# A change to a kernel

A Trainium2 kernel in raw Bass. Each change is traced through the code before it is run; then its result is given, and at the end why.

## The inputs

From the reference program:

~~~python
D_MODEL = 1024
BATCH = 1
SEQ = 256
DEPTH = 1
HEAD_DIM = 64
S5_CH = D_MODEL // 4
S5_GROUP = 16
S5_NGROUPS = S5_CH // S5_GROUP
S5_STATE = 64
S5_DT_MIN = 1e-3
S5_DT_MAX = 1e-1
MOBA_HEADS = D_MODEL // 128
MOBA_W = MOBA_HEADS * HEAD_DIM
MOBA_BLOCK = 256
MOBA_TOPK = 3
MOBA_QCHUNK = 32
ROPE_THETA = 500000.0
ROPE_DIMS = HEAD_DIM // 4
RET_HEADS = D_MODEL // 256
RET_W = RET_HEADS * HEAD_DIM
RET_CHUNK = 128
RET_ANGLE_BASE = 10000.0
MIX_W = S5_CH + MOBA_W + RET_W
SPLIT_SIZES = (S5_CH, MOBA_W, MOBA_W, MOBA_W, RET_W, RET_W, RET_W, RET_W)
IN_W = sum(SPLIT_SIZES)
SPLIT_POINTS = tuple(sum(SPLIT_SIZES[:i + 1]) for i in range(len(SPLIT_SIZES) - 1))
PEER_KEYS = 128
PEER_EXPERTS = PEER_KEYS * PEER_KEYS
PEER_HEADS = 8
PEER_TOPK = 16
PEER_QDIM = 128
PEER_CHUNK = 128
EPS = 1e-6
kernel_name = 'hymba_s5_moba_retnet_peer'
_drawn_inputs = setup_inputs
def setup_inputs(seed: int = 0) -> dict:
    key = jax.random.key(seed)
    ks = jax.random.split(key, 24)
    L, D, f32 = DEPTH, D_MODEL, jnp.float32
    nrm = lambda k, shp, sc: jax.random.normal(k, shp, f32) * sc
    gain = lambda k, n: 1.0 + 0.02 * jax.random.normal(k, (L, n), f32)
    return {
        'x': jax.random.normal(ks[0], (BATCH, SEQ, D), f32),
        'norm1_g': gain(ks[1], D),
        'w_in': nrm(ks[2], (L, D, IN_W), D ** -0.5),
        's5_lam_re': -0.5 + nrm(ks[3], (L, S5_NGROUPS, S5_STATE), 0.01),
        's5_lam_im': math.pi * jnp.arange(S5_STATE, dtype=f32) + nrm(ks[4], (L, S5_NGROUPS, S5_STATE), 0.01),
        's5_log_dt': jax.random.uniform(ks[5], (L, S5_NGROUPS), f32, math.log(S5_DT_MIN), math.log(S5_DT_MAX)),
        's5_b_re': nrm(ks[6], (L, S5_NGROUPS, S5_STATE, S5_GROUP), (2 * S5_GROUP) ** -0.5),
        's5_b_im': nrm(ks[7], (L, S5_NGROUPS, S5_STATE, S5_GROUP), (2 * S5_GROUP) ** -0.5),
        's5_c_re': nrm(ks[8], (L, S5_NGROUPS, S5_GROUP, S5_STATE), (2 * S5_STATE) ** -0.5),
        's5_c_im': nrm(ks[9], (L, S5_NGROUPS, S5_GROUP, S5_STATE), (2 * S5_STATE) ** -0.5),
        's5_d': nrm(ks[10], (L, S5_CH), 1.0),
        's5_w_glu': nrm(ks[11], (L, S5_CH, S5_CH), S5_CH ** -0.5),
        'moba_q_g': gain(ks[12], HEAD_DIM),
        'moba_k_g': gain(ks[13], HEAD_DIM),
        'mix_out_g': gain(ks[14], MIX_W),
        'w_out': nrm(ks[15], (L, MIX_W, D), 0.5 * MIX_W ** -0.5),
        'norm2_g': gain(ks[16], D),
        'peer_w_q': nrm(ks[17], (L, D, PEER_HEADS * PEER_QDIM), D ** -0.5),
        'peer_sub_keys': nrm(ks[18], (L, PEER_HEADS, 2, PEER_KEYS, PEER_QDIM // 2), (PEER_QDIM // 2) ** -0.5),
        'peer_u': nrm(ks[19], (L, PEER_EXPERTS, D), D ** -0.5),
        'peer_v': nrm(ks[20], (L, PEER_EXPERTS, D), D ** -0.5),
    }
def setup_inputs(seed=0):
    import zlib
    import numpy as np
    out = dict(_drawn_inputs(seed))
    spreads = {}
    factors = {'norm1_g': 3.977,
     's5_lam_re': 64.0,
     's5_lam_im': 28.024,
     's5_log_dt': 32.68,
     's5_b_re': 38.528,
     's5_b_im': 39.912,
     's5_c_re': 40.104,
     's5_c_im': 40.216,
     'moba_q_g': 8.0,
     'moba_k_g': 8.0,
     'mix_out_g': 6.727,
     'norm2_g': 8.0,
     'peer_w_q': 4.113,
     'peer_sub_keys': 4.102,
     'peer_u': 4.575,
     'peer_v': 4.104}
    for name, (base, spread) in spreads.items():
        noise = np.random.default_rng([zlib.crc32(name.encode()), seed]).standard_normal(out[name].shape)
        drawn = base * np.exp(spread * noise) if base else spread * noise
        out[name] = __import__('jax').numpy.asarray(drawn.astype(out[name].dtype))
    for name, factor in factors.items():
        out[name] = (out[name] * factor).astype(out[name].dtype)
    return out
~~~

## The kernel

This version passes the check below. Parts that the changes do not touch are left out, as marked.

~~~python
from contextlib import ExitStack
import numpy as np
import concourse.bass as bass
from concourse import mybir
F32 = mybir.dt.float32
F32R = mybir.dt.float32r
U32 = mybir.dt.uint32
ALU = mybir.AluOpType
ACT = mybir.ActivationFunctionType
AX = mybir.AxisListType
P = 128
S = 256
TT = S // P
D = 1024
KC = D // P
# ... lines 16 to 18 left out
S5_T = S5_NG * S5_STATE // P
S5_C = S5_CH // P
# ... lines 21 to 23 left out
ROPE = HD // 4
# ... lines 25 to 30 left out
CHUNK = 512
W_SLOTS = 3
FRONT = 5 * KC
TAIL = FRONT + 4 * KC
# ... lines 35 to 39 left out
HALF = D // 2
# ... lines 41 to 59 left out
C_ID, C_IOTA = 0, P
C_N = P + S
ROPE_N = 2 * TT * ROPE
# ... lines 63 to 67 left out
class Chain:
    def __init__(self, eng, sem):
        self.eng, self.sem, self.n = eng, sem, 0
    def did(self, ins):
        self.n += 1
        ins.then_inc(self.sem, 1)
    def settle(self):
        self.eng.wait_ge(self.sem, self.n)
def build(nc, x, w_in, vecs, consts, rots, decay, mask, s5_b, s5_c, w_glu, w_out, w_q, keys, u_t, v, out, spill):
    with ExitStack() as ctx:
        def sb(name, shape, dt=F32):
            return ctx.enter_context(nc.sbuf_tensor(name, shape, dt))
        def sem(name):
            return ctx.enter_context(nc.semaphore(name))
        xs = sb("xs", [P, TT, D])
# ... lines 83 to 98 left out
        ps = ctx.enter_context(nc.psum_tensor("ps", [P, 8, 512], F32))
# ... lines 100 to 102 left out
        ident = con[:, C_ID:C_ID + P]
# ... lines 104 to 112 left out
        w_ring = [take(KC * CHUNK).rearrange("p (k n) -> p k n", k=KC) for _ in range(W_SLOTS)]
        hT = take(KC * S).rearrange("p (k t) -> p k t", k=KC)
        done_proj = hT.rearrange("p k t -> p (k t)")
        xn = take(TT * D).rearrange("p (t d) -> p t d", t=TT)
# ... lines 117 to 119 left out
        uT = take(S5_C * S).rearrange("p (c t) -> p c t", c=S5_C)
# ... lines 121 to 135 left out
        tables = w_ring[1].rearrange("p k n -> p (k n)")
# ... lines 137 to 143 left out
        rawf = raw[:].rearrange("p a b -> p (a b)")
        mask_s = rawf[:, 0:S]
        rope_q = rawf[:, 320:384].rearrange("p (f t d) -> p f t d", f=2, t=TT)
        both = lambda a: a.rearrange("p (f t d) -> p f t d", f=2, t=TT)
        rope, ret_turn = both(rawf[:, 256:256 + ROPE_N]), both(rawf[:, 1024:1024 + TURN_N])
        u_tok = rawf[:, 512:1024].rearrange("p (t d) -> p t d", t=TT)
        glu_s = rawf[:, 1280:1280 + S5_C * S5_CH].rearrange("p (c n) -> p c n", c=S5_C)
        bT = rawf[:, 1792:1792 + 4 * P].rearrange("p (a s) -> p a s", a=4)
        b_s = rawf[:, 2304:2304 + 512].rearrange("p (r j c) -> p r j c", r=2, j=S5_T)
        c_s = rawf[:, 2816:2816 + 512].rearrange("p (r j c) -> p r j c", r=2, j=S5_T)
        bb = rawf[:, 3328:3328 + 512].rearrange("p (r j c) -> p r j c", r=2, j=S5_T)
        c_neg = b_s
        silu_t = rawf[:, 3328:3328 + 512].rearrange("p (t d) -> p t d", t=TT)
        decay_s = acts[:]
        hj = route_t[:].rearrange("p a b -> p (a b)")
        gate_s = hj[:, 0:S5_C * S]
# ... lines 160 to 172 stand in the diff
        ang_ready, trig_ready = sem("angles_ready"), sem("trig_ready")
        turn_ready, phase_ready = sem("phase_turns_ready"), sem("phases_ready")
        bb_ready, bT_psum, bT_ready = sem("bb_ready"), sem("bT_in_psum"), sem("bT_ready")
# ... lines 176 to 178 left out
        states_ready, c_ready, y_psum, y_lin, y_ready = sem("states_ready"), sem("c_negated"), sem("y_in_psum"), sem("y_linear"), sem("y_ready")
        glu_psum, gate_ready, ya_ready = sem("glu_in_psum"), sem("glu_gate_ready"), sem("ya_ready")
# ... lines 181 to 187 left out
        pT_psum, pT_ready = sem("probs_t_in_psum"), sem("probs_t_ready")
# ... lines 189 to 209 left out
        V = nc.vector
        A = nc.scalar
# ... lines 212 to 221 left out
        ss_x, ss_2, rx, rstd = tiny(TT), tiny(4), tiny(TT), tiny(32)
        dt, expo, mag, ang, kk, s1, c1, half = (tiny(8) for _ in range(8))
        ar, ai, den, fr, fi, q1, q2, q3 = (tiny(8) for _ in range(8))
# ... lines 225 to 233 left out
        w_src = [w_in[:, 0:S5_CH]] + [w_in[:, a:a + CHUNK] for a in starts]
        w_src += [w[:, CHUNK * n:CHUNK * (n + 1)] for w in (w_out, w_q) for n in range(2)]
        W_N = len(w_src)
# ... lines 237 to 248 left out
        def _(sp):
            sp.dma_start(vec[:], vecs).then_inc(params_in, 16)
            sp.dma_start(ident, consts[:, C_ID:C_ID + P]).then_inc(con_in, 16)
            for t in range(TT):
                sp.dma_start(xs[:, t, :], x[t * P:(t + 1) * P, :]).then_inc(x_in[t], 16)
            first = w_src[0].rearrange("(k p) n -> p k n", p=P)
            sp.dma_start(w_ring[0][:, 0:4, 0:S5_CH], first[:, 0:4]).then_inc(first_in, 16)
# ... lines 256 to 264 stand in the diff
                    sp.dma_start(mask_s, mask).then_inc(consts_in, 16)
                    sp.dma_start(decay_s, decay).then_inc(consts_in, 16)
                    sp.wait_ge(u_psum, TT)
                elif 3 < n <= 8:
                    sp.wait_ge(lo_ready, KC * (n - W_SLOTS))
                elif n > 8:
                    sp.wait_ge(lo_ready, FRONT + KC * (n - W_SLOTS - 5))
                sp.dma_start(w_ring[n % W_SLOTS], w_src[n].rearrange("(k p) n -> p k n", p=P))\
                    .then_inc(w_in_sem[n % W_SLOTS], 16)
            def load_tile(weights, tile, s):
                sp.dma_start(raw[:, s, :], weights[tile]).then_inc(raw_in[s], 16)
            sp.wait_ge(ret_mix, 1)
            sp.wait_ge(moba_mix, 1)
            sp.wait_ge(s5_mix, 1)
            for s in range(UN):
                load_tile(u_t, s, s)
            sp.wait_ge(lo_ready, FRONT + 2 * KC)
            sp.dma_start(keys_s, keys).then_inc(keys_in, 16)
            def keys_turn(t, weights, nxt, store):
                for s in range(UN):
                    sp.wait_ge(lo_ready, TAIL + 8 * t + 2 * s + 2)
                    load_tile(weights, nxt + s, s)
                    if store and s % 2:
                        sp.wait_ge(act_ready, UN * t + s + 1)
                        sp.dma_start(spill[2 * t + s // 2], acts[:, s - 1:s + 1, :].rearrange("p a t -> p (a t)"))\
                            .then_inc(spilled[s // 2], 16)
            with sp.Fori(0, TURNS - 1) as t:
                keys_turn(t, u_t, UN * t + UN, True)
            keys_turn(TURNS - 1, v, NT - UN, False)
            for b in range(2):
                sp.wait_ge(spilled[b], 16 * (TURNS - 1))
            with sp.Fori(0, TURNS - 1) as t:
                for s in range(UN):
                    if s % 2:
                        sp.wait_ge(product_done, UN * t + s + 1)
                        sp.dma_start(acts[:, s - 1:s + 1, :].rearrange("p a t -> p (a t)"), spill[2 * t + s // 2])\
                            .then_inc(acts_in[s // 2], 16)
                    sp.wait_ge(v_lo_ready, 8 * t + 2 * s + 2)
                    load_tile(v, UN * t + s, s)
            for n in range(2 * TT):
                sp.wait_ge(sum_ready, n + 1)
                h, t = n // TT, n % TT
                sp.dma_start(out[t * P:(t + 1) * P, h * HALF:(h + 1) * HALF],
                             xs[:, t, h * HALF:(h + 1) * HALF]).then_inc(stored, 16)
            sp.wait_ge(stored, 16 * 2 * TT)
        @block.tensor
        def _(pe):
            def transpose_rows(src, loaded=None):
                for t in range(TT):
                    if loaded:
                        pe.wait_ge(loaded[t], 16)
                    for k in range(KC):
                        mm = pe.transpose(ps[:, k // 2, (k % 2) * S + t * P:(k % 2) * S + (t + 1) * P],
                                          src[:, t, k * P:(k + 1) * P], ident)
                        if t == TT - 1 and k % 2:
                            mm.then_inc(t_psum, 1)
            def keep_warm(operand, bank, n):
                for _ in range(n):
                    pe.matmul(ps[:, bank, 0:P], operand, operand, start=True, stop=True)
            def drive(n):
                for r in range(2):
                    for jj in range(2):
                        j = 2 * (n % 2) + jj
                        mm = pe.matmul(ps[:, 6 + jj, r * S:(r + 1) * S], bT[32 * j:32 * j + 32, r * 2 + n // 2, :],
                                       uT[32 * j:32 * j + 32, n // 2, :], start=True, stop=True)
# ... lines 330 to 337 left out
            pe.wait_ge(zeros_ready, 1)
            keep_warm(mv[:, 0, 0:P], 7, 9)
            pe.wait_ge(con_in, 16)
            transpose_rows(xs, x_in)
            for k in range(KC):
                if k == 0:
                    pe.wait_ge(first_in, 16)
                if k == 4:
                    pe.wait_ge(w_in_sem[0], 16)
                pe.wait_ge(full_act if k < 4 else full_dve, k % 4 + 1)
                for t in range(TT):
                    mm = pe.matmul(ps[:, 4 + 3 * t, 0:S5_CH], hT[:, k, t * P:(t + 1) * P], w_ring[0][:, k, 0:S5_CH],
# ... lines 350 to 352 left out
            def by_slices(n, ks):
                for k in ks:
                    m = KC * (n - 1) + k
                    if n == 1:
# ... lines 357 to 363 stand in the diff
                    if k == 0 and n == 4:
                        pe.wait_ge(proj_ready, 4)
                    if k == 0 and n == 5:
                        pe.wait_ge(ret_rot_ready, 1)
                    pe.wait_ge(lo_ready, m + 1)
                    for t in range(TT):
                        r = slice(t * P, (t + 1) * P)
                        mm = halves_product(ps[:, 2 * ((n - 1) % 2) + t, :],
                                            [(h_hi[:, k, r], h_lo[:, k, r], w_hi[:, m % 4, :], w_lo[:, m % 4, :])],
                                            k == 0, k == KC - 1)
                    mm.then_inc(half_used, 1)
            def turn_heads(a):
# ... lines 376 to 378 left out
                for h in range(4):
                    for t in range(TT):
                        mm = pe.transpose(ps[:, 4 + h // 2, (h % 2) * S + t * P:(h % 2) * S + (t + 1) * P],
                                          qk[:, t, a * MW + h * P:a * MW + (h + 1) * P], ident)
                mm.then_inc(rotT_psum, 1)
            def late_scores(i):
# ... lines 385 to 388 left out
                for h in (2 * i, 2 * i + 1):
                    for o_ in range(2):
                        r = slice(HD * o_, HD * (o_ + 1))
# ... lines 392 to 413 stand in the diff
            pe.wait_ge(turn_ready, 2)
            drive(1)
            by_slices(2, range(6, KC))
            turn_heads(0)
            by_slices(3, range(0, 6))
            pe.wait_ge(states_ready, 2)
            drive(2)
            by_slices(3, range(6, KC))
            by_slices(4, range(0, 1))
            turn_heads(1)
            by_slices(4, range(1, 3))
            late_scores(0)
            by_slices(4, range(3, 6))
            late_scores(1)
            by_slices(4, range(6, KC))
            pe.wait_ge(s_read, 2)
            for h in range(4):
                for o_ in range(2):
                    r = slice(HD * o_, HD * (o_ + 1))
                    mm = pe.matmul(ps[:, 4 + o_, h * P:(h + 1) * P], mqT[r, h, 0:P], mkT[r, h, 0:P], start=True, stop=True)
            mm.then_inc(s_psum, 1)
            by_slices(5, range(0, 3))
            pe.wait_ge(proj_ready, 6)
            for a in range(2):
                for h in range(2):
                    for t in range(TT):
                        mm = pe.transpose(ps[:, 2 + a, h * S + t * P:h * S + (t + 1) * P],
                                          ret[:, t, a * RW + h * P:a * RW + (h + 1) * P], ident)
            mm.then_inc(retT_psum, 1)
            by_slices(5, range(3, 6))
            pe.wait_ge(states_ready, 3)
            drive(3)
            by_slices(5, range(6, KC))
            def turn(bank, blocks):
                for h, src in enumerate(blocks):
                    mm = pe.transpose(ps[:, bank, h * P:(h + 1) * P], src, ident)
# ... lines 450 to 456 left out
            for h in range(2):
                for o_ in range(2):
                    r = slice(HD * o_, HD * (o_ + 1))
                    pe.matmul(ps[:, o_, h * S:(h + 1) * S], rkT[r, h, 0:P], rqT[r, h, :], start=True, stop=True)
            for h in range(2):
                for o_ in range(2):
                    r = slice(HD * o_, HD * (o_ + 1))
# ... lines 464 to 476 stand in the diff
                mm = pe.matmul(ps[:, 4, c], att0[:, g // 4, g % 4, :], mv[:, 0, c], start=True, stop=True)
            mm.then_inc(o_psum, 1)
            pe.wait_ge(c_ready, 1)
            pe.wait_ge(states_ready, 4)
            for c in range(S5_C):
# ... lines 482 to 488 left out
            for h in range(RH):
                vc = slice(2 * RW + h * HD, 2 * RW + (h + 1) * HD)
                pe.matmul(ps[:, 2, h * HD:(h + 1) * HD], rP0[:, h, 0:P], ret[:, 0, vc], start=True, stop=True)
                o1 = ps[:, 2, RW + h * HD:RW + (h + 1) * HD]
# ... lines 493 to 510 stand in the diff
                        k = MIX_ORDER[2 * pair + c]
                        mm = pe.transpose(ps[:, MIX_BANKS[pair], c * S + t * P:c * S + (t + 1) * P],
                                          ymix[:, t, k * P:(k + 1) * P], ident)
                mm.then_inc(t_psum, 1)
            def out_slices(n, places):
                for i in places:
                    k = MIX_ORDER[i]
                    if n == 0:
                        pe.wait_ge(th_ready, KC + i + 1)
                        pe.wait_ge(tl_ready, KC + i + 1)
                    pe.wait_ge(lo_ready, FRONT + KC * n + i + 1)
                    for t in range(TT):
                        r = slice(t * P, (t + 1) * P)
                        mm = halves_product(ps[:, OUT_BANKS[n][t], :],
                                            [(h_hi[:, k, r], h_lo[:, k, r], w_hi[:, i % 4, :], w_lo[:, i % 4, :])],
                                            i == 0, i == KC - 1)
# ... lines 527 to 532 stand in the diff
            transpose_mix(2)
            pe.wait_ge(ya_ready, 1)
            for t in range(TT):
# ... lines 536 to 549 stand in the diff
                        pe.wait_ge(th_ready, 2 * KC + k + 1)
                        pe.wait_ge(tl_ready, 2 * KC + k + 1)
                    pe.wait_ge(lo_ready, FRONT + KC * (2 + n) + k + 1)
                    for h in range(4):
                        c = slice(h * P, (h + 1) * P)
# ... lines 555 to 558 left out
            def key_scores(t):
                for h in range(PH):
                    for c in range(2):
                        r = slice(HD * c, HD * (c + 1))
# ... lines 563 to 565 left out
            def keys_turn(t, groups=None, first=False, first_group=False):
                for s in range(UN):
# ... lines 568 to 571 left out
                    for h in range(2):
                        pe.wait_ge(lo_ready, TAIL + 8 * t + 2 * s + h + 1)
# ... lines 574 to 625 left out
        def _(dve):
            ch = Chain(dve, dve_steps)
            did, settle = ch.did, ch.settle
# ... lines 629 to 632 left out
            def tt(out_, a, b, op):
                return V.tensor_tensor(out_, a, b, op)
            def variance(sums_, at, n, scale, eps=EPS):
                V.tensor_scalar(std[:, at:at + n], sums_, scale, eps, ALU.mult, ALU.add).then_inc(var_ready, 1)
                n_var[0] += 1
                return n_var[0]
            def rstd_of(n_th, at, n, dst):
                dve.wait_ge(std_ready, n_th)
                return V.reciprocal(dst, std[:, at:at + n])
            V.memset(mv[:, 0, 0:P], 0.0).then_inc(zeros_ready, 1)
            V.memset(quarter, float(np.pi / 2)).then_inc(zeros_ready, 1)
# ... lines 644 to 675 left out
            did(V.reciprocal(den, den))
            dve.wait_ge(sumsq_x, TT)
            x_var = variance(ss_x, 0, TT, 1.0 / D)
            for k in range(4, KC):
                dve.wait_ge(t_psum, k // 2 + 1)
# ... lines 681 to 683 left out
            def phase_turns(c, bank):
                js = slice(4 * c, 4 * c + 4)
                turns = ps[:, bank:bank + 2, :].rearrange("p b (j t) -> p b j t", j=2)
                pair = lambda a: a.rearrange("p (b j) t -> p b j t", b=2)
                now = times.unsqueeze(1).unsqueeze(1).to_broadcast([P, 2, 2, S])
                rate = phi[:, js].rearrange("p (b j) -> p b j", b=2).unsqueeze(3).to_broadcast([P, 2, 2, S])
                step(tt(turns, now, rate, ALU.mult))
                step(V.tensor_scalar(pair(xr[:, js]), turns, ROUND, None, ALU.add))
                V.scalar_tensor_tensor(pair(zb[:, js]), pair(xr[:, js]), -ROUND, turns, ALU.add, ALU.subtract)\
                    .then_inc(turn_ready, 1)
            dve.wait_ge(times_in, 16)
            phase_turns(0, 2)
# ... lines 696 to 700 left out
            settle()
# ... lines 702 to 704 left out
            did(tt(q3, ai, lr, ALU.mult))
            did(tt(kk, ar, li, ALU.mult))
            settle()
# ... lines 708 to 724 stand in the diff
            tt(bb[:, 1], bb[:, 1], t_b, ALU.add).then_inc(bb_ready, 1)
            dve.wait_ge(bb_ready, 1)
            def rotate(dst_, x_, m, cos, sin, turned, scales):
# ... lines 728 to 734 left out
                settle()
# ... lines 736 to 738 left out
                settle()
# ... lines 740 to 758 left out
            def states(n):
                js = slice(2 * n, 2 * n + 2)
                dve.wait_ge(phase_ready, 2 * (n // 2) + 2)
                dve.wait_ge(bu_psum, n + 1)
                did(tt(drive_c, zr_p, pc[:, js], ALU.mult))
                did(tt(drive_s, zr_p, pS[:, js], ALU.mult))
                settle()
                did(tt(zr_p, zi_p, pS[:, js], ALU.mult))
                settle()
                did(tt(zi_p, zi_p, pc[:, js], ALU.mult))
                settle()
                did(tt(zr_p, zr_p, drive_c, ALU.add))
                did(tt(zi_p, zi_p, drive_s, ALU.subtract))
                settle()
                for jj in range(2):
                    for z in (zr_p, zi_p):
                        did(V.tensor_tensor_scan(z[:, jj], mag[:, 2 * n + jj:2 * n + jj + 1].to_broadcast([P, S]), z[:, jj],
                                                 0.0, ALU.mult, ALU.add))
                settle()
                did(tt(xr[:, js], zi_p, pc[:, js], ALU.mult))
                did(tt(zb[:, js], zi_p, pS[:, js], ALU.mult))
                settle()
                did(tt(pc[:, js], zr_p, pc[:, js], ALU.mult))
                tt(pS[:, js], zr_p, pS[:, js], ALU.mult).then_inc(states_ready, 1)
                dve.wait_ge(states_ready, n + 1)
                settle()
            def late_scores(i):
# ... lines 786 to 794 left out
                settle()
# ... lines 796 to 798 left out
                    did(V.tensor_reduce(hmax[:, 8 + g:10 + g], att1[:, g:g + 2], AX.X, ALU.max, negate=True))
                settle()
# ... lines 801 to 811 stand in the diff
            did(tt(rope_q[:, 0], rope[:, 0], cols(V_GQK, ROPE).unsqueeze(1).to_broadcast([P, TT, ROPE]), ALU.mult))
# ... lines 813 to 818 stand in the diff
            dve.wait_ge(proj_ready, 2)
            rotate([q4[:, t, :, 0:ROPE] for t in range(TT)], psum_heads(0), half_rope, rope_q[:, 0], rope_q[:, 1], scratch(ROPE),
                   rx_t).then_inc(rot_ready, 1)
            dve.wait_ge(rot_ready, 1)
            settle()
            states(1)
# ... lines 825 to 831 left out
            settle()
# ... lines 833 to 843 left out
            settle()
# ... lines 845 to 848 left out
            settle()
# ... lines 850 to 909 left out
            step(rstd_of(o_var, 8, 16, rstd[:, 8:24]))
            step(tt(hsum, hsum, rstd[:, 8:24], ALU.mult))
# ... lines 912 to 920 left out
            V.scalar_tensor_tensor(uT[:], gate_s.rearrange("p (c t) -> p c t", c=S5_C), 1.0, uT[:], ALU.add,
# ... lines 922 to 925 left out
            step(rstd_of(a_var, 24, TT, rstd[:, 24:24 + TT]))
            for t in range(TT):
                ins = V.tensor_scalar(ymix[:, t, 0:S5_CH], ps[:, 6, t * S5_CH:(t + 1) * S5_CH], rstd[:, 24 + t:25 + t], None,
# ... lines 929 to 934 left out
            for n in range(2):
                dve.wait_ge(half_used, FRONT + KC * (n + 1))
                for t in range(TT):
                    c = slice(CHUNK * n, CHUNK * (n + 1))
                    tt(xs[:, t, c], xs[:, t, c], ps[:, OUT_BANKS[n][t], :], ALU.add).then_inc(sum2_ready, 1)
            dve.wait_ge(sumsq_2, 4)
# ... lines 941 to 947 stand in the diff
                    did(V.max(d_[:, 0:8], s_))
                settle()
# ... lines 950 to 952 left out
                settle()
                for d_, x_ in zip(dst, scratch):
                    did(V.max(d_[:, 8:16], x_))
                settle()
                for d_, w_, x_ in zip(dst, where, scratch):
                    did(V.max_index(w_[:, 8:16], d_[:, 8:16], x_))
                settle()
# ... lines 960 to 1028 left out
            def product(t, s, tile, first=False):
                if first:
                    dve.wait_ge(act_ready, NT - UN + s + 1)
                else:
                    if s % 2 == 0:
                        dve.wait_ge(acts_in[s // 2], 16 * t)
                    dve.wait_ge(half_used, TAIL + 2 * NT + 8 * t + 2 * s - 6)
# ... lines 1036 to 1041 left out
            def value_low(t, s, h):
                slot = 2 * (s % 2) + h
                dve.wait_ge(hi_ready, TAIL + 2 * NT + 8 * t + 2 * s + h + 1)
                tt(w_lo[:, slot, :], raw[:, s, h * HALF:(h + 1) * HALF], w_hi[:, slot, :].bitcast(F32),
# ... lines 1046 to 1060 left out
            for h in range(2):
                dve.wait_ge(half_used, TAIL + 4 * NT - 1 + h)
                for t in range(TT):
                    c = slice(h * HALF, (h + 1) * HALF)
                    tt(xs[:, t, c], xs[:, t, c], ps[:, 4 + 2 * h + t, :], ALU.add).then_inc(sum_ready, 1)
        @block.scalar
        def _(act):
            ch = Chain(act, act_steps)
            did, settle = ch.did, ch.settle
            n_std = [0]
            def root(n, at=0):
                n_std[0] += 1
                act.wait_ge(var_ready, n_std[0])
                A.activation(std[:, at:at + n], std[:, at:at + n], ACT.Sqrt).then_inc(std_ready, 1)
# ... lines 1075 to 1081 stand in the diff
                    A.activation(w_hi[:, m % 4, :], w_ring[n % W_SLOTS][:, k, :], ACT.Copy).then_inc(hi_ready, 1)
            def transposed_high(gain, n, order=range(KC), banks=range(4), first=0):
                for i, k in enumerate(order, first):
                    act.wait_ge(t_psum, 4 * n + i // 2 + 1)
                    A.activation(h_hi[:, k, :], ps[:, banks[i // 2], (i % 2) * S:(i % 2 + 1) * S], ACT.Copy,
                                 scale=cols(gain + k, 1)).then_inc(th_ready, 1)
            def squares_x(t):
                act.wait_ge(x_in[t], 16)
# ... lines 1090 to 1099 stand in the diff
            def full(k):
                act.wait_ge(t_psum, k // 2 + 1)
                A.activation(hT[:, k, :], ps[:, k // 2, (k % 2) * S:(k % 2 + 1) * S], ACT.Copy,
                             scale=cols(V_G1 + k, 1)).then_inc(full_act, 1)
            def rounded(ks):
                for k in ks:
                    act.wait_ge(full_act if k < 4 else full_dve, k % 4 + 1)
                    A.activation(h_hi[:, k, :], hT[:, k, :], ACT.Copy).then_inc(th_ready, 1)
            dst = [qk[:, :, 0:MW], ps[:, 4:6, :], None, ret[:, :, 2 * RW:4 * RW], mv]
            def projected(n):
                act.wait_ge(half_used, KC * (n + 1))
                for t in range(TT):
                    A.activation(dst[n][:, t, :], ps[:, 2 * (n % 2) + t, :], ACT.Copy,
                                 scale=rx[:, t:t + 1]).then_inc(proj_ready, 1)
# ... lines 1114 to 1118 left out
            def heads_back(a, d_):
                act.wait_ge(rotT_psum, a + 1)
                A.activation(d_, ps[:, 4:6, :].rearrange("p b (h t) -> p (b h) t", h=2), ACT.Copy).then_inc(rotT_ready, 1)
            def exps(places):
                for a, g in places:
                    q_at_ = 8 * (g // 8) + 2 * (g % 4) + g % 8 // 4
                    A.activation(a, a, ACT.Exp, bias=hmax[:, g:g + 1], scale=qk_rstd[:, q_at_:q_at_ + 1],
                                 accum_out=hsum[:, g:g + 1]).then_inc(exp_ready, 1)
            def late_exps(i):
                act.wait_ge(max_ready, i + 1)
                exps([(att1[:, g, :], 8 + g) for g in (2 * i, 2 * i + 1, 4 + 2 * i, 5 + 2 * i)])
            def probs_back(n, bank, d_):
                act.wait_ge(pT_psum, n + 1)
                A.activation(d_, ps[:, bank, :].rearrange("p (h k) -> p h k", h=4), ACT.Copy).then_inc(pT_ready, 1)
# ... lines 1133 to 1141 left out
            rounded(range(0, 4))
            act.wait_ge(ang_ready, 1)
            did(A.activation(s1, ang, ACT.Sin))
# ... lines 1145 to 1169 stand in the diff
            projected(1)
            square_heads(1)
            slices_high(range(19, 24))
            root(32)
            slices_high(range(24, 28))
            heads_back(1, mkT)
# ... lines 1176 to 1189 stand in the diff
            slices_high(range(39, 40))
            A.activation(spare, quarter, ACT.Gelu_apprx_tanh)
            act.wait_ge(proj_ready, 6)
            A.activation(silu_t, ret[:, :, 3 * RW:4 * RW], ACT.Tanh, scale=0.5).then_inc(silu_ready, 1)
# ... lines 1194 to 1200 left out
            slices_high(range(FRONT, FRONT + 4))
# ... lines 1202 to 1206 left out
            A.activation(uT, uT, ACT.Gelu_apprx_tanh).then_inc(y_ready, 1)
# ... lines 1208 to 1213 left out
            act.wait_ge(glu_psum, 1)
            A.activation(gate_s, ps[:, 7, :], ACT.Tanh, scale=0.5).then_inc(gate_ready, 1)
            slices_high(range(FRONT + 4, FRONT + 5))
            transposed_high(V_GM, 1, MIX_ORDER[2:6], MIX_BANKS, 2)
            slices_high(range(FRONT + 5, FRONT + 6))
# ... lines 1219 to 1223 left out
            slices_high(range(FRONT + 6, FRONT + 8))
            transposed_high(V_GM, 1, MIX_ORDER[6:8], MIX_BANKS, 6)
            slices_high(range(FRONT + 8, FRONT + 2 * KC))
            for n in range(2):
                for t in range(TT):
                    c = slice(CHUNK * n, CHUNK * (n + 1))
                    act.wait_ge(sum2_ready, TT * n + t + 1)
                    A.activation(done_proj[:, CHUNK * t:CHUNK * (t + 1)] if n == 0 else
                                 done_proj[:, 1024 + CHUNK * t:1024 + CHUNK * (t + 1)], xs[:, t, c], ACT.Square,
# ... lines 1233 to 1239 stand in the diff
            slices_high(range(FRONT + 2 * KC + 4, FRONT + 3 * KC))
            def queries(n):
                act.wait_ge(half_used, FRONT + KC * (3 + n))
                for h in range(4):
                    A.activation(pqT[:, 4 * n + h, :], ps[:, 4 * (1 - n) + h, 0:S], ACT.Copy).then_inc(pq_ready, 1)
            slices_high(range(FRONT + 3 * KC, FRONT + 3 * KC + 4))
            queries(0)
            slices_high(range(FRONT + 3 * KC + 4, TAIL))
            def key_scores(t, b):
                act.wait_ge(sc_psum, t + 1)
                A.activation(sc[:, t, b // 2, 4 * (b % 2):4 * (b % 2) + 4, :],
                             ps[:, 4 + b, :].rearrange("p (h n) -> p h n", h=4), ACT.Copy).then_inc(sc_ready, 1)
            def high(n, s, turn, halves=(0, 1)):
                act.wait_ge(raw_in[s], 16 * turn + 16)
                for h in halves:
                    act.wait_ge(half_used, TAIL + 2 * n + h - 3)
                    A.activation(w_hi[:, 2 * (s % 2) + h, :], raw[:, s, h * HALF:(h + 1) * HALF], ACT.Copy)\
                        .then_inc(hi_ready, 1)
            def keys_turn(t, groups=None, first=False, first_group=False, extra=None):
                for s in range(UN):
# ... lines 1260 to 1267 left out
                    act.wait_ge(half_used, TAIL + 2 * n + 2)
                    A.activation(acts[:, s, :], ps[:, s % 2, 0:S], ACT.Gelu_apprx_tanh).then_inc(act_ready, 1)
            def group_out(g, b):
                act.wait_ge(group_psum, g + 1)
                parts = ps[:, 4 + 2 * b:6 + 2 * b, :].rearrange("p b (t a i) -> p (b t) a i", t=2, a=2)
                A.activation(routing[:, bass.ds(g * GT, GT), :], parts[:, :, 0, :], ACT.Copy).then_inc(group_high, 1)
# ... lines 1274 to 1285 left out
            def route_rows(s):
                if s < 2:
                    act.wait_ge(route_psum, 1)
                    for t in range(TT):
                        c = slice(t * P, (t + 1) * P)
                        if s == 0:
                            A.activation(route_t[:, 0:2, c], ps[:, 4 + t, 0:2 * P].rearrange("p (a t) -> p a t", a=2),
                                         ACT.Copy).then_inc(route_ready, 1)
                        else:
                            A.activation(route_t[:, 2, c].bitcast(F32R), ps[:, 4 + t, 2 * P:3 * P],
                                         ACT.Copy).then_inc(route_ready, 1)
# ... lines 1297 to 1302 left out
            def weighted_high(t, s):
                act.wait_ge(product_done, UN * t + s + 1)
                A.activation(a_hi[:, s, :], weighted[:, s % 2, :], ACT.Copy).then_inc(wh_ready, 1)
# ... lines 1306 to 1320 left out
        def _(pool):
            G = nc.gpsimd
            ch = Chain(pool, pool_steps)
            did, settle = ch.did, ch.settle
            def slices_low(ms):
                for m in ms:
                    n, k = slice_place(m)
                    pool.wait_ge(hi_ready, m + 1)
                    G.tensor_tensor(w_lo[:, m % 4, :], w_ring[n % W_SLOTS][:, k, :],
                                    w_hi[:, m % 4, :].bitcast(F32), ALU.subtract).then_inc(lo_ready, 1)
# ... lines 1331 to 1337 stand in the diff
                        pool.wait_ge(hi_ready, TAIL + 8 * t + 2 * s + h + 1)
                        slot = 2 * (s % 2) + h
                        G.tensor_tensor(w_lo[:, slot, :], raw[:, s, h * HALF:(h + 1) * HALF],
# ... lines 1341 to 1343 left out
def host_constants():
# ... lines 1345 to 1353 left out
    rots = np.concatenate([tile(twice(f_(a), sign)) for a in (ang, rang) for f_, sign in ((np.cos, 1), (np.sin, -1))], axis=1)
# ... lines 1355 to 1360 left out
    return consts, rots, decay, mask
def layout(inputs):
# ... lines 1363 to 1378 left out
    consts, rots, decay, mask = host_constants()
# ... lines 1380 to 1401 left out
~~~

## The check

Each version is built for the chip and then run in the instruction-level simulator with its race detector on. The run must end, and the outputs must be finite and agree with the reference within bounds. A version can fail by a data race, a semaphore race, a deadlock, NaN or inf, wrong values, a read of memory that it has not written, or a refusal by the build. The simulator fills memory that was never written with NaN and refuses most reads of bytes that still belong to an earlier tile. The race detector takes semaphore waits and drains, with what follows from them, as order. Queue order serves between TensorE's matmuls and transposes, except in the row-tile case below; on another engine it does not order a compute instruction's write after an earlier compute instruction's read, whatever the distance. It also counts as data races, when nothing orders them, two engines on one PSUM bank and 32-partition quadrant, reads included; two matmuls from different row tiles of one tiling mode into one bank and quadrant; and two Pool instructions in which different Q7 cores both read or both write the same 16 partitions, the cores being counted from each operand's start partition. A wait on an engine's compute instruction covers its earlier compute instructions. Most reads of SBUF or PSUM bytes last written under another tensor's name are refused, padding included.

## Change 1, to the kernel above

~~~diff
--- before.py
+++ after.py
@@ -160,13 +160,15 @@
         drive_c, drive_s = (hj[:, 512 * i:512 * (i + 1)].rearrange("p (j t) -> p j t", j=2) for i in range(2))
         zeros_ready = sem("zeros_ready")
         first_in, times_in, u_psum = sem("first_weights_in"), sem("times_in"), sem("u_in_psum")
+        second_in, rope_in = sem("second_weights_in"), sem("rope_in")
         full_act, full_dve = sem("h_full_by_act"), sem("h_full_by_dve")
         x_in, con_in = [sem("x_in0"), sem("x_in1")], sem("identity_in")
         params_in, s5_b_in, consts_in = sem("params_in"), sem("s5_b_in"), sem("consts_in")
         w_in_sem = [sem(f"weights_in{i}") for i in range(W_SLOTS)]
         keys_in = sem("keys_in")
         dve_steps, act_steps, pool_steps = sem("dve_steps"), sem("act_steps"), sem("pool_steps")
-        sumsq_x, var_ready, std_ready, xn_ready = sem("sumsq_x"), sem("var_ready"), sem("std_ready"), sem("xn_ready")
+        sumsq_x, var_ready, std_ready, xn_ready = sem("sumsq_x"), sem("var_ready"), sem("std_ready"), sem("xn0_ready")
+        xn1_ready = sem("xn1_ready")
         rx_ready = sem("rstd_x_ready")
         t_psum, hT_ready = sem("transposes_in_psum"), sem("hT_ready")
         expo_ready, mag_ready = sem("exponent_ready"), sem("mag_ready")
@@ -256,9 +258,12 @@
             sp.dma_start(times, consts[:, C_IOTA:C_N]).then_inc(times_in, 16)
             sp.dma_start(w_ring[0][:, 4:KC, 0:S5_CH], first[:, 4:KC]).then_inc(w_in_sem[0], 16)
             sp.dma_start(rawf[:, 2304:2816], s5_b).then_inc(s5_b_in, 16)
-            for n in range(1, W_N):
+            second = w_src[1].rearrange("(k p) n -> p k n", p=P)
+            sp.dma_start(w_ring[1][:, 0:4], second[:, 0:4]).then_inc(second_in, 16)
+            sp.dma_start(w_ring[1][:, 4:KC], second[:, 4:KC]).then_inc(w_in_sem[1], 16)
+            sp.dma_start(rawf[:, 256:256 + ROPE_N], rots[:, 0:ROPE_N]).then_inc(rope_in, 16)
+            for n in range(2, W_N):
                 if n == 3:
-                    sp.dma_start(rawf[:, 256:256 + ROPE_N], rots[:, 0:ROPE_N]).then_inc(consts_in, 16)
                     sp.dma_start(rawf[:, 1024:1024 + TURN_N], rots[:, ROPE_N:ROPE_N + TURN_N]).then_inc(consts_in, 16)
                     sp.dma_start(rawf[:, 2816:3328], s5_c).then_inc(consts_in, 16)
                     sp.dma_start(glu_s, w_glu.rearrange("(c p) n -> p c n", p=P)).then_inc(consts_in, 16)
@@ -357,7 +362,7 @@
                         pe.wait_ge(th_ready, k + 1)
                         pe.wait_ge(tl_ready, k + 1)
                     if k == 0 and n == 2:
-                        pe.wait_ge(turn_ready, 1)
+                        pe.wait_ge(bb_ready, 1)
                     if k == 0 and n == 3:
                         pe.wait_ge(proj_ready, 2)
                         pe.wait_ge(rot_ready, 1)
@@ -392,22 +397,23 @@
                         mm = pe.matmul(ps[:, 4 + o_, (h % 2) * S:(h % 2 + 1) * S], mqT[r, h, P:S], mkT[r, h, :],
                                        start=True, stop=True)
                 mm.then_inc(s_psum, 1)
-            by_slices(1, range(0, 1))
             pe.wait_ge(u_tok_ready, TT)
             for c in range(S5_C):
                 for t in range(TT):
                     mm = pe.transpose(ps[:, 5, c * S + t * P:c * S + (t + 1) * P], u_tok[:, t, c * P:(c + 1) * P], ident)
             mm.then_inc(uT_psum, 1)
+            by_slices(1, range(0, 1))
             pe.wait_ge(bb_ready, 1)
             for r in range(2):
                 for c in range(S5_C):
                     mm = pe.transpose(ps[:, 6, (r * 2 + c) * P:(r * 2 + c + 1) * P],
                                       bb[:, r, 4 * c:4 * c + 4, :].rearrange("p j c -> p (j c)"), ident)
             mm.then_inc(bT_psum, 1)
-            by_slices(1, range(1, 3))
+            by_slices(1, range(1, 2))
             pe.wait_ge(u_ready, 1)
             pe.wait_ge(bT_ready, 1)
             drive(0)
+            by_slices(1, range(2, 3))
             by_slices(1, range(3, KC))
             by_slices(2, range(0, 6))
             pe.wait_ge(states_ready, 1)
@@ -464,13 +470,13 @@
                     mm = pe.matmul(ps[:, 2 + o_, h * P:(h + 1) * P], rkT[r, h, P:S], rqT[r, h, P:S], start=True, stop=True)
             mm.then_inc(rs_psum, 1)
             pe.wait_ge(exp_ready, 16)
-            pe.wait_ge(pT_ready, 2)
             for b in range(2):
+                pe.wait_ge(pT_ready, 1 + b)
                 turn(4 + b, [att0[:, b, h, :] for h in range(4)])
-            pe.wait_ge(pT_ready, 4)
             for b in range(2):
+                pe.wait_ge(pT_ready, 3 + b)
                 turn(4 + b, [att1[:, 4 * b + h, P:S] for h in range(4)])
-            pe.wait_ge(pT_ready, 6)
+            pe.wait_ge(pT_ready, 5)
             for h in range(MH):
                 g = 4 * (h % 2) + h // 2
                 c = slice(h * HD, (h + 1) * HD)
@@ -493,18 +499,13 @@
                 pe.matmul(o1, rP0[:, h, P:S], ret[:, 0, vc], start=True, stop=False)
                 mm = pe.matmul(o1, rP1[:, h, :], ret[:, 1, vc], start=False, stop=True)
             mm.then_inc(ret_o_psum, 1)
+            pe.wait_ge(pT_ready, 6)
             for h in range(MH):
                 g = 4 * (h % 2) + h // 2
                 c = slice(h * HD, (h + 1) * HD)
                 pe.matmul(ps[:, 5, c], att1[:, g, 0:P], mv[:, 0, c], start=True, stop=False)
                 mm = pe.matmul(ps[:, 5, c], att1[:, g, P:S], mv[:, 1, c], start=False, stop=True)
             mm.then_inc(o_psum, 1)
-            pe.wait_ge(y_ready, 1)
-            for m in range(S5_C):
-                for c in range(S5_C):
-                    mm = pe.matmul(ps[:, 7, m * S:(m + 1) * S], glu_s[:, c, m * P:(m + 1) * P], uT[:, c, :],
-                                   start=(c == 0), stop=(c == S5_C - 1))
-            mm.then_inc(glu_psum, 1)
             def transpose_mix(pair):
                 for t in range(TT):
                     for c in range(2):
@@ -527,6 +528,12 @@
                     mm.then_inc(half_used, 1)
             pe.wait_ge(ret_mix, 1)
             transpose_mix(0)
+            pe.wait_ge(y_ready, 1)
+            for m in range(S5_C):
+                for c in range(S5_C):
+                    mm = pe.matmul(ps[:, 7, m * S:(m + 1) * S], glu_s[:, c, m * P:(m + 1) * P], uT[:, c, :],
+                                   start=(c == 0), stop=(c == S5_C - 1))
+            mm.then_inc(glu_psum, 1)
             out_slices(0, range(0, 2))
             pe.wait_ge(moba_mix, 1)
             transpose_mix(1)
@@ -536,14 +543,21 @@
                 for c in range(S5_C):
                     mm = pe.transpose(ps[:, 6, t * S5_CH + c * P:t * S5_CH + (c + 1) * P], uT[:, c, t * P:(t + 1) * P], ident)
             mm.then_inc(yaT_psum, 1)
-            out_slices(0, range(2, 6))
+            out_slices(0, range(2, 5))
             pe.wait_ge(s5_mix, 1)
             transpose_mix(3)
-            out_slices(0, range(6, KC))
+            out_slices(0, range(5, KC))
             out_slices(1, range(KC))
-            keep_warm(ident, 3, 30)
-            pe.wait_ge(xn_ready, TT)
-            transpose_rows(xn)
+            keep_warm(ident, 4, 20)
+            for half_ in range(2):
+                pe.wait_ge(xn_ready, half_ + 1)
+                pe.wait_ge(xn1_ready, half_ + 1)
+                for k in range(4 * half_, 4 * half_ + 4):
+                    for t in range(TT):
+                        mm = pe.transpose(ps[:, k // 2, (k % 2) * S + t * P:(k % 2) * S + (t + 1) * P],
+                                          xn[:, t, k * P:(k + 1) * P], ident)
+                    if k % 2:
+                        mm.then_inc(t_psum, 1)
             for n in range(2):
                 for k in range(KC):
                     if n == 0:
@@ -708,17 +722,18 @@
             did(tt(fr, q1, q2, ALU.add))
             did(tt(fi, q3, kk, ALU.subtract))
             settle()
-            did(tt(fr, fr, den, ALU.mult))
-            did(tt(fi, fi, den, ALU.mult))
+            fr_p, fi_p = ps[:, 2, 0:8], ps[:, 2, 8:16]
+            did(tt(fr_p, fr, den, ALU.mult))
+            did(tt(fi_p, fi, den, ALU.mult))
             settle()
             dve.wait_ge(s5_b_in, 16)
             wide = lambda a: a.unsqueeze(2).to_broadcast([P, S5_T, 32])
-            t_a = hj[:, 0:256].rearrange("p (j c) -> p j c", j=S5_T)
-            t_b = hj[:, 256:512].rearrange("p (j c) -> p j c", j=S5_T)
-            did(tt(bb[:, 0], b_s[:, 0], wide(fr), ALU.mult))
-            did(tt(t_a, b_s[:, 1], wide(fi), ALU.mult))
-            did(tt(bb[:, 1], b_s[:, 1], wide(fr), ALU.mult))
-            did(tt(t_b, b_s[:, 0], wide(fi), ALU.mult))
+            t_a = ps[:, 3, 0:256].rearrange("p (j c) -> p j c", j=S5_T)
+            t_b = ps[:, 3, 256:512].rearrange("p (j c) -> p j c", j=S5_T)
+            did(tt(bb[:, 0], b_s[:, 0], wide(fr_p), ALU.mult))
+            did(tt(t_a, b_s[:, 1], wide(fi_p), ALU.mult))
+            did(tt(bb[:, 1], b_s[:, 1], wide(fr_p), ALU.mult))
+            did(tt(t_b, b_s[:, 0], wide(fi_p), ALU.mult))
             settle()
             did(tt(bb[:, 0], bb[:, 0], t_a, ALU.subtract))
             settle()
@@ -801,11 +816,7 @@
                 pick = lambda a, order: a[:, 8:16].rearrange(order, o=2)[:, :, 2 * i:2 * i + 2]
                 tt(pick(hmax, "p (o h) -> p o h"), pick(hmax, "p (o h) -> p o h"), pick(qk_rstd, "p (h o) -> p o h"),
                    ALU.mult).then_inc(max_ready, 1)
-            states(0)
-            dve.wait_ge(turn_ready, 1)
-            phase_turns(1, 6)
-            dve.wait_ge(turn_ready, S5_C)
-            dve.wait_ge(consts_in, 96)
+            dve.wait_ge(rope_in, 16)
             did(tt(cols(V_GQK + HD + ROPE, HD - ROPE), cols(V_GQK + HD + ROPE, HD - ROPE), cols(V_GQK + ROPE, HD - ROPE),
                    ALU.mult))
             half_rope = ROPE // 2
@@ -813,6 +824,12 @@
             for a, b in ((0, half_rope), (half_rope, 0)):
                 did(tt(rope_q[:, 1, :, a:a + half_rope], rope[:, 1, :, a:a + half_rope],
                        cols(V_GQK + b, half_rope).unsqueeze(1).to_broadcast([P, TT, half_rope]), ALU.mult))
+            settle()
+            states(0)
+            dve.wait_ge(turn_ready, 1)
+            phase_turns(1, 6)
+            dve.wait_ge(turn_ready, S5_C)
+            dve.wait_ge(consts_in, 80)
             head_sums(0)
             settle()
             q4, k4 = by_head(0), by_head(1)
@@ -941,7 +958,9 @@
             step(tt(ss_x, ss_2[:, 0:2], ss_2[:, 2:4], ALU.add))
             x_var = variance(ss_x, 0, TT, 1.0 / D)
             step(rstd_of(x_var, 0, TT, rstd[:, 0:TT]))
-            V.tensor_scalar(xn[:, 0, :], xs[:, 0, :], rstd[:, 0:1], None, ALU.mult).then_inc(xn_ready, 1)
+            for half_ in range(2):
+                c = slice(HALF * half_, HALF * (half_ + 1))
+                V.tensor_scalar(xn[:, 0, c], xs[:, 0, c], rstd[:, 0:1], None, ALU.mult).then_inc(xn_ready, 1)
             transposed_low(V_G2, 2)
             def best(dst, where, src, scratch):
                 for d_, s_ in zip(dst, src):
@@ -1075,7 +1094,9 @@
             def slices_high(ms):
                 for m in ms:
                     n, k = slice_place(m)
-                    if m % KC == 0:
+                    if m == 0:
+                        act.wait_ge(second_in, 16)
+                    elif m % KC == 0 or m == 4:
                         act.wait_ge(w_in_sem[n % W_SLOTS], 16 * (n // W_SLOTS + 1))
                     if m >= 4:
                         act.wait_ge(half_used, m - 3)
@@ -1090,10 +1111,12 @@
                 if t:
                     act.wait_ge(sumsq_x, t)
                 A.activation(xn[:, t, :], xs[:, t, :], ACT.Square, accum_out=ss_x[:, t:t + 1]).then_inc(sumsq_x, 1)
-            def phases(c):
+            def phase_sines(c):
                 js = slice(4 * c, 4 * c + 4)
                 act.wait_ge(turn_ready, c + 1)
                 A.activation(pS[:, js], zb[:, js], ACT.Sin, scale=-2 * PI_LOW).then_inc(phase_ready, 1)
+            def phase_cosines(c):
+                js = slice(4 * c, 4 * c + 4)
                 did(A.activation(xr[:, js], zb[:, js], ACT.Abs))
                 settle()
                 A.activation(pc[:, js], xr[:, js], ACT.Sin, bias=quarter, scale=-2 * PI_LOW).then_inc(phase_ready, 1)
@@ -1145,25 +1168,28 @@
             settle()
             A.activation(c1, half, ACT.Sin).then_inc(trig_ready, 1)
             rounded(range(4, KC))
-            slices_high(range(0, 2))
+            slices_high(range(0, 1))
             act.wait_ge(rx_ready, 1)
             act.wait_ge(u_psum, TT)
             for t in range(TT):
                 A.activation(u_tok[:, t, :], ps[:, 4 + 3 * t, 0:S5_CH], ACT.Copy,
                              scale=rx[:, t:t + 1]).then_inc(u_tok_ready, 1)
-            slices_high(range(2, 3))
-            act.wait_ge(zeros_ready, 2)
-            phases(0)
+            slices_high(range(1, 2))
             act.wait_ge(uT_psum, 1)
             A.activation(uT, ps[:, 5, :].rearrange("p (c t) -> p c t", c=S5_C), ACT.Copy).then_inc(u_ready, 1)
-            slices_high(range(3, 4))
+            slices_high(range(2, 3))
+            phase_sines(0)
             act.wait_ge(bT_psum, 1)
             A.activation(bT, ps[:, 6, :].rearrange("p (a s) -> p a s", a=4), ACT.Copy).then_inc(bT_ready, 1)
+            slices_high(range(3, 4))
+            act.wait_ge(zeros_ready, 2)
+            phase_cosines(0)
             slices_high(range(4, 11))
             projected(0)
             square_heads(0)
             slices_high(range(11, 15))
-            phases(1)
+            phase_sines(1)
+            phase_cosines(1)
             slices_high(range(15, 19))
             heads_back(0, mqT)
             act.wait_ge(rotT_ready, 1)
@@ -1176,14 +1202,15 @@
             slices_high(range(28, 32))
             late_exps(0)
             slices_high(range(32, 34))
-            late_exps(1)
             projected(3)
             slices_high(range(34, 36))
+            late_exps(1)
+            slices_high(range(36, 37))
             act.wait_ge(max_ready, 3)
             exps([(att0[:, g // 4, g % 4, :], g) for g in range(4)])
-            slices_high(range(36, 37))
+            slices_high(range(37, 38))
             exps([(att0[:, g // 4, g % 4, :], g) for g in range(4, MH)])
-            slices_high(range(37, 39))
+            slices_high(range(38, 39))
             act.wait_ge(retT_psum, 1)
             A.activation(rqT, ps[:, 2, :].rearrange("p (h t) -> p h t", h=2), ACT.Copy).then_inc(retT_ready, 1)
             A.activation(rkT, ps[:, 3, :].rearrange("p (h t) -> p h t", h=2), ACT.Copy).then_inc(retT_ready, 1)
@@ -1233,7 +1260,9 @@
                                  accum_out=ss_2[:, 2 * n + t:2 * n + t + 1]).then_inc(sumsq_2, 1)
             root(TT)
             act.wait_ge(xn_ready, 1)
-            A.activation(xn[:, 1, :], xs[:, 1, :], ACT.Copy, scale=rstd[:, 1:2]).then_inc(xn_ready, 1)
+            for half_ in range(2):
+                c = slice(HALF * half_, HALF * (half_ + 1))
+                A.activation(xn[:, 1, c], xs[:, 1, c], ACT.Copy, scale=rstd[:, 1:2]).then_inc(xn1_ready, 1)
             slices_high(range(FRONT + 2 * KC, FRONT + 2 * KC + 3))
             transposed_high(V_G2, 2)
             slices_high(range(FRONT + 2 * KC + 3, FRONT + 2 * KC + 4))
@@ -1331,7 +1360,9 @@
             for k in range(KC):
                 pool.wait_ge(th_ready, k + 1)
                 G.tensor_tensor(h_lo[:, k, :], hT[:, k, :], h_hi[:, k, :].bitcast(F32), ALU.subtract).then_inc(tl_ready, 1)
-            slices_low(range(0, TAIL))
+                if k > 4:
+                    slices_low(range(k - 5, k - 4))
+            slices_low(range(3, TAIL))
             def low(t):
                 for s in range(UN):
                     for h in range(2):
~~~

### Trace

1. The hunks, in order.
- New semaphores: `second_in`, `rope_in`, `xn1_ready`.
- SP: the load of `w_ring[1]` is split in two. The rope table moves ahead of the loop under its own semaphore, and the loop starts at n=2.
- PE: `by_slices(2)` waits `bb_ready` instead of `turn_ready`. The `u_tok` transposes (bank 5) move before slice 0, and `drive(0)` (banks 6, 7) before slice 2.
- PE: the `pT_ready` waits are split per bank; 6 moves before the bank 5 products.
- PE: the glu matmuls (bank 7) follow `transpose_mix(0)`. `out_slices(0)` splits at 5. `keep_warm` uses bank 4. The xn transposes go by halves.
- DVE: `fr_p`, `fi_p` go to bank 2, and `t_a`, `t_b` to bank 3. The rope block moves before `states(0)`. `consts_in` 96 becomes 80. xn row 0 is written in halves.
- ACT: changed weight waits, split `phases`, reordered slices and exps, xn row 1 in halves.
- Pool: `slices_low` 0 to 2 are interleaved with `h_lo`.

2. Weight split. ACT at m=0 waits `second_in` 16, which covers k=0..3. At m=4 it waits `w_in_sem[1]` ≥ 16·(1//3+1)=16, which covers k=4..7. Pool reads `w_ring[1]` only after `hi_ready` m+1, so it inherits those waits. The reload at n=4 adds the second 16 after `lo_ready` 8, so m=4 has already consumed the first. No increment can meet the wrong wait.

3. Constants. Five DMAs remain on `consts_in`: turns, `s5_c`, glu, mask, decay. 5·16=80 matches the new wait. The rope table is 64 columns, 256..319, and `rope_q` starts at 320. DVE waits `rope_in` 16 before reading the table, and the added `settle()` closes the block. The table had no gate before its DMA in the old place either, and the visible early raw slices (`b_s` 2304..) do not meet it. Any other reader of `consts_in` is in left-out lines.

4. Does the PSUM scratch collide? `phase_turns(0, 2)` writes banks 2 and 3, and its last instruction reads them with only `turn_ready`. Before `fr_p` is written, DVE runs `did(tt(q3, ...))` and `settle()`; that wait covers earlier DVE instructions, the reader included. PE next writes banks 2 and 3 in `by_slices(2)`, after `bb_ready` 1. That increment sits on the last add, which reads `t_b`; the wait also covers the `t_a` subtraction. ACT's `full` reads banks 0 and 1, and slice group 1 writes 0 and 1.

5. Operand legality there. Each product has one SBUF tensor and one PSUM tensor. The Trainium skill allows VectorE at most one tensor input from PSUM, and both the subtraction and the addition keep to that. Outputs are fp32. Shapes: `ps[:, 2, 0:8]` is [P, 8], broadcast to 8×32=256, the width of `t_a`. Each product is settled before use.

6. Is there a cycle among PE, ACT and Pool at the start? ACT runs `rounded` 0..7, high 0, `u_tok`, high 1, uT copy, high 2, sines, bT copy, high 3. Pool after k=5 waits `hi_ready` 1, which follows all the `rounded` work. After k=6 it waits 2, needing `u_psum` and `rx_ready`, neither of which needs Pool. After k=7 it waits 3, needing `uT_psum`, which PE now gives before slice 0. PE slice 0 needs `tl_ready` 1 and `lo_ready` 1; slice 1 needs 2 and 2. bT needs `bb_ready` from DVE and PE's bb transposes before slice 1; DVE's visible waits here are on ACT and SP. Slice 3 needs `hi_ready` 4, after bT. Every wait looks backwards.

7. `drive(0)` into bank 6 waits `bT_ready`. Bank 7 held the second u projection, read by ACT before `u_tok_ready` 2, which PE has awaited. `phase_cosines(0)` follows the sines, hence the `turn_ready` wait; it waits `zeros_ready` 2 for `quarter`. `states(0)` waits `phase_ready` 2, both increments from ACT in order.

8. ACT reorder. `projected(3)` waits `half_used` 32; PE's slices 30 and 31 need `hi_ready` 32, reached before `late_exps(0)`. `late_exps(1)` comes after high 35. PE needs `lo_ready` 35 for slices 32..34, and those are ahead. Slices 36 and 37 wait `half_used` 33 and 34, given before the retention transposes. `exp_ready` still counts late ones first, then att0.

9. `pT_ready`. The two first turns are in left-out lines; the old waits of 2 and 4 before two turns each, and of 6 before the products, fit banks 4 and 5 alternating. Then bank 4 needs 1, 3, 5 and bank 5 needs 2, 4, 6: exactly the new waits. The bank 4 product reads att0, returned at 3 and 4, and 5 covers that. The bank 5 product reads att1 after 6.

10. Does the glu move deadlock? PE now waits `ret_mix` before glu. ACT waits `glu_psum` at the gate, and `transposed_high(..., 2)` follows that gate. `ret_mix` must not need the gate. Printed DVE order puts the gate product after the head normalisation, but the `ret_mix` line is left out. Previously, out slices 0 and 1 preceded the `moba_mix` wait too. Nothing printed closes a cycle. Whether `MIX_BANKS[0]` leaned on the earlier `y_ready` wait depends on left-out values.

11. `out_slices(0, 2..4)` needs slices up to FRONT+4, issued by ACT before `transposed_high` and before the s5 root. Moving slice 5 later only loosens it.

12. `keep_warm(ident, 4, 20)`: would it overwrite an unread output? At `out_slices(0, 0..1)` banks 4 and 5 still hold attention outputs until `moba_mix`, so `OUT_BANKS[0]` cannot hold 4. `OUT_BANKS[1]` is left out; 6 and 7 would be free through `s5_mix` and `ya_ready`, but the line that decides is not printed. Mix data in bank 4 would be read before `th_ready` and `tl_ready` 16, awaited by PE.

13. xn halves. DVE gives `xn_ready` 1, 2; ACT waits 1, which follows rstd, and gives `xn1_ready` 1, 2. Half 0 is columns 0..511, k=0..3; half 1 is k=4..7. `t_psum` rises four times, as before. `xn_ready` 1 also covers DVE's reads of the out banks before transposes into 0..3. Separate semaphores keep each count to one engine.

14. Weighing. No fault follows from the printed lines. The riskiest new access is the scratch in banks 2 and 3, closed by `bb_ready` on the last add together with PE's wait. The residual doubt is in bank 4 of `keep_warm` and the hidden bank lists. The forecast is that it passes.

Verdict before the run: it passes the check (chance of passing: 79 in 100).

### Result

The version passed the check. It also gave the right result on a Trainium2 chip.

## Why change 1 passed

A near version failed with a semaphore race:

~~~text
SemaphoreRace: PE (I-976) waits for semaphore $124 xn_ready >= 2, which can be met by DVE (I-2735) (incremented it to 1), DVE (I-2736) (incremented it to 2) and also by DVE (I-2735) (incremented it to 1), Activation (I-3833) (incremented it to 3), Activation (I-3834) (incremented it to 4): on hardware the wait may pass after either.
~~~

From that version to this one:

~~~diff
--- before.py
+++ after.py
@@ -168,5 +168,6 @@
         keys_in = sem("keys_in")
         dve_steps, act_steps, pool_steps = sem("dve_steps"), sem("act_steps"), sem("pool_steps")
-        sumsq_x, var_ready, std_ready, xn_ready = sem("sumsq_x"), sem("var_ready"), sem("std_ready"), sem("xn_ready")
+        sumsq_x, var_ready, std_ready, xn_ready = sem("sumsq_x"), sem("var_ready"), sem("std_ready"), sem("xn0_ready")
+        xn1_ready = sem("xn1_ready")
         rx_ready = sem("rstd_x_ready")
         t_psum, hT_ready = sem("transposes_in_psum"), sem("hT_ready")
@@ -550,5 +551,6 @@
             keep_warm(ident, 4, 20)
             for half_ in range(2):
-                pe.wait_ge(xn_ready, TT * (half_ + 1))
+                pe.wait_ge(xn_ready, half_ + 1)
+                pe.wait_ge(xn1_ready, half_ + 1)
                 for k in range(4 * half_, 4 * half_ + 4):
                     for t in range(TT):
@@ -1261,5 +1263,5 @@
             for half_ in range(2):
                 c = slice(HALF * half_, HALF * (half_ + 1))
-                A.activation(xn[:, 1, c], xs[:, 1, c], ACT.Copy, scale=rstd[:, 1:2]).then_inc(xn_ready, 1)
+                A.activation(xn[:, 1, c], xs[:, 1, c], ACT.Copy, scale=rstd[:, 1:2]).then_inc(xn1_ready, 1)
             slices_high(range(FRONT + 2 * KC, FRONT + 2 * KC + 3))
             transposed_high(V_G2, 2)
~~~

The riskiest place is the second normalised input, `xn`, written in column halves by two engines. DVE writes row 0 and signals `xn_ready`; ACT writes row 1 and signals `xn1_ready`. PE transposes columns 0..511 of both rows first, so it needs one increment from each engine. It waits `xn_ready` at `half_ + 1` and `xn1_ready` at `half_ + 1`.

In the near version both engines raised `xn_ready`, and PE waited for `TT * (half_ + 1)`, that is 2 and then 4. ACT starts after `act.wait_ge(xn_ready, 1)`, so DVE's second half and ACT's first half are unordered. The count 2 can come from DVE's two halves (I-2735, I-2736), or from I-2735 plus Activation increments (I-3833, I-3834). In the first case row 1's first half need not be written when PE reads it. The message names exactly this wait. The rule, stated by the message, is that different increments must not be able to meet one wait.

With one semaphore per writing engine, each count names one half of one row. ACT's own wait for 1 on `xn_ready` can, as in the near version, be met only by DVE's first half, which follows `rstd`.

The trace in hindsight. The forecast was right. Step 13 decided it: "Separate semaphores keep each count to one engine" is the line that the near version lacks, though step 14 ranked the bank 2 and 3 scratch as riskier.

Step 6 is false in one detail: "DVE's visible waits here are on ACT and SP" leaves out the printed `dve.wait_ge(t_psum, k // 2 + 1)`, a wait on PE. It is harmless, because PE's transposes of `xs` come before slice 0. Step 5's "Each product has one SBUF tensor and one PSUM tensor" holds for the four products with `b_s`; the two that write `fr_p` and `fi_p` read two SBUF tensors, which is within the PSUM rule too. 

Steps 3, 4, 9, 10 and 12 leaned on left-out lines: other `consts_in` readers, the lines before the scratch writes, the first two turns, the `ret_mix` line with `MIX_BANKS`, and `OUT_BANKS`. The pass settles those doubts for the simulator, and the chip run gave the right result.

To carry over. When a transfer is split into parts written by two engines, check that each wait's count on a shared semaphore can be reached by only one set of increments; where compute instructions write the parts, as here, one semaphore per writing engine makes each count name one part.
